# A change to a kernel

A Trainium2 kernel in raw Bass. Each change is traced through the code before it is run; then its result is given, and at the end why.

## The inputs

From the reference program:

~~~python
D_MODEL = 1024
BATCH = 1
SEQ = 512
DEPTH = 2
N_HEADS = 16
N_KV_GROUPS = 2
HEADS_PER_GROUP = N_HEADS // N_KV_GROUPS
HEAD_DIM = 64
N_KV_PARTS = 6
N_BRANCH = 3
L_CMP = 32
STRIDE_CMP = 16
L_SLC = 64
N_SEL = 16
WINDOW = 512
Q_CHUNK = 64
CONV_WIDTH = 31
FFN_HIDDEN = -(-(8 * D_MODEL) // (3 * 256)) * 256
EPS = 1e-6
NEG = -1e30
FORCE = 1e9
CHUNK = 64
N_MEM = 256
A_GROUPS = 4
A_GROUP_DIM = 128
A_WIDTH = A_GROUPS * A_GROUP_DIM
A_BLOCK = 128
FOX_HEADS = 8
FOX_HEAD_DIM = 64
FOX_WIDTH = FOX_HEADS * FOX_HEAD_DIM
Q_BLOCK = 128
POOL_WINDOWS = (2, 4, 8, 16)
POOL_GROUP_DIM = 128
POOL_WIDTH = len(POOL_WINDOWS) * POOL_GROUP_DIM
CONV_WIDTH_2 = 512
CONV_K = 3
MIX_WIDTH = 1024
EVEN_IN = 2 * A_WIDTH + 3 * FOX_WIDTH + FOX_HEADS
ODD_IN = POOL_WIDTH + 3 * CONV_WIDTH_2
XA_HEADS = 4
XA_HEAD_DIM = 128
XA_WIDTH = XA_HEADS * XA_HEAD_DIM
D_FF = -(-(8 * D_MODEL) // (3 * 256)) * 256
N_EVEN = (DEPTH + 1) // 2
N_ODD = DEPTH // 2
_drawn_inputs = setup_inputs
def setup_inputs(seed=0):
    out = dict(first_inputs(seed))
    for name, value in second_inputs(seed + 1).items():
        if name != "x":
            out[name + "_2"] = value
    return out
def setup_inputs(seed=0):
    import zlib
    import numpy as np
    out = dict(_drawn_inputs(seed))
    spreads = {}
    factors = {'a_ln_b': 2.719,
     'cmp_pos_k': 8.0,
     'b_norm': 3.994,
     'g_xa_2': 8.0,
     'g_mem_2': 5.565,
     'xa_gq_2': 8.0,
     'xa_gk_2': 8.0,
     'e_g_qn_2': 6.368,
     'e_g_kn_2': 5.733,
     'o_s_pool_2': 3.029}
    for name, (base, spread) in spreads.items():
        noise = np.random.default_rng([zlib.crc32(name.encode()), seed]).standard_normal(out[name].shape)
        drawn = base * np.exp(spread * noise) if base else spread * noise
        out[name] = __import__('jax').numpy.asarray(drawn.astype(out[name].dtype))
    for name, factor in factors.items():
        out[name] = (out[name] * factor).astype(out[name].dtype)
    return out
~~~

## The kernel

This version passes the check below. Parts that the changes do not touch are left out, as marked.

~~~python
from contextlib import ExitStack
import numpy as np
import concourse.bass as bass
from concourse import mybir
F32 = mybir.dt.float32
FR = mybir.dt.float32r
ALU = mybir.AluOpType
ACT = mybir.ActivationFunctionType
AXX = mybir.AxisListType.X
P = 128
S = 512
NT = S // P
# ... lines 13 to 16 left out
HALF = 64
# ... lines 18 to 21 left out
TAPS = 31
# ... lines 23 to 34 left out
RING_BANKS = 4
# ... lines 36 to 41 left out
AT = {}
# ... lines 43 to 51 left out
        self.sem, self.total = sem, 0
# ... lines 53 to 71 left out
        self.at = 16640
# ... lines 73 to 96 left out
        self.rstd_tok = self.place("rstd_tok", [P, NT])
# ... lines 98 to 104 left out
        self.banks_freed = self.flag("banks_freed")
        self.consts = self.flag("consts")
# ... lines 107 to 197 left out
        fn, mix, both = (slice(AT[n], AT[n] + KD) for n in ("final_norm", "g_mix", "fn_mix"))
# ... lines 199 to 215 left out
    def __init__(self, c, gain, norm=None):
        self.c, self.gain, self.norm = c, gain, norm
# ... lines 218 to 269 left out
        self.stat, self.root, self.done = c.flag("stat"), c.flag("root_s"), c.flag("rstd_s")
# ... lines 271 to 311 left out
class DoubleNorm(Norm):
# ... lines 313 to 316 left out
        self.stat, self.root, self.done = c.flag("stat"), c.flag("root_s"), c.flag("rstd_s")
        self.spread = c.flag("rstd_spread")
        self.stat0, self.root0, self.first = self.stat.reserve(1), self.root.reserve(2), self.done.reserve(6)
# ... lines 320 to 322 left out
        self.one, self.two = c.small[:, 240:240 + NT], c.small[:, 244:244 + NT]
# ... lines 324 to 338 left out
        for bank, r in ((self.BANK, self.one), (4, c.rstd_tok)):
# ... lines 340 to 350 left out
    def vector(self, dve):
# ... lines 352 to 356 left out
        dve.wait_ge(self.done.sem, self.first + 2)
        dve.tensor_tensor(self.two, self.two, self.one, ALU.mult).then_inc(self.done.sem, 1)
        dve.wait_ge(self.root.sem, self.root0 + 2)
        dve.reciprocal(c.rstd_tok[:], c.root_tok[:]).then_inc(self.done.sem, 1)
        dve.wait_ge(self.done.sem, self.first + 4)
        dve.tensor_tensor(c.rstd_tok[:], c.rstd_tok[:], self.one, ALU.mult).then_inc(self.done.sem, 1)
# ... lines 363 to 367 left out
        dve.wait_ge(self.done.sem, self.first + 6)
class Gated(Stage):
    def __init__(self, c, weights, pairs, source, norm, hidden=None, conv=None):
        self.c, self.weights, self.pairs, self.source, self.norm = c, weights, pairs, source, norm
        self.hidden, self.conv, self.taps = hidden, conv, None
        self.panel0, self.product0 = c.take_panels(2 * pairs), c.take_products(2 * pairs)
# ... lines 374 to 406 left out
    def scalar(self, act):
# ... lines 408 to 411 left out
        def four(i):
            for r in range(2):
# ... lines 414 to 423 left out
                if self.hidden:
                    act.wait_ge(self.made.sem, self.made0 + r + 1 + 2 * i)
                    c.nc.scalar.activation(self.hidden[0][:, bass.ds(2 * i + r, 1), :],
                                           c.up[:, r:r + 1, :], ACT.Copy).then_inc(self.high.sem, 1)
        repeat(act, self.pairs // 2, four, straight=bool(self.taps))
    def vector(self, dve):
# ... lines 430 to 433 left out
        def four(i):
            for r in range(2):
                dve.wait_ge(c.panels_used.sem, self.panel0 + 2 * r + 1 + 4 * i)
                bank = (self.product0 + 2 * r) % RING_BANKS
                dve.tensor_tensor(c.pre[:, r, :], c.psum[:, bank, :], c.rstd[:], ALU.mult).then_inc(
# ... lines 439 to 445 left out
                bank = (self.product0 + 2 * r + 1) % RING_BANKS
                dve.tensor_tensor(c.up[:, r, :], c.psum[:, bank, :], c.rstd[:], ALU.mult).then_inc(
# ... lines 448 to 464 left out
class Residual(Stage):
# ... lines 466 to 469 left out
        self.norm = c.last_norm
        self.per = KD * len(cuts) // pack
        self.panel0, self.product0 = c.take_panels(self.per), c.take_products(KD)
# ... lines 473 to 530 left out
    def gpsimd(self, pool):
# ... lines 532 to 534 left out
        pool.wait_ge(self.norm.stat.sem, self.norm.stat0 + 1)
# ... lines 536 to 557 left out
    def scalar(self, act):
        c = self.c
        def turn(i):
            for m in range(self.body):
                if self.gain:
                    at = bass.ds(self.body * i + m, 1)
                    act.wait_ge(c.banks_freed.sem, self.product0 + m + 1 + self.body * i)
                    c.nc.scalar.activation(c.xh[:, at, :], c.x[:, at, :], ACT.Copy,
                                           scale=c.col(self.gain[0], self.gain[1] + m + self.body * i)).then_inc(
                        self.high.sem, 1)
                if self.weighted:
                    after(act, self.w_summed, m + self.body * i)
                    act.activation(c.up[:, m % 2, :].rearrange("p (a n) -> p a n", a=1), c.x[:, at, :], ACT.Square,
                                   scale=c.col("final_norm", m + self.body * i)).then_inc(self.w_squared.sem, 1)
# ... lines 572 to 579 left out
    def vector(self, dve):
        c = self.c
        def turn(i):
            for m in range(self.body):
# ... lines 584 to 589 left out
                bank = (self.product0 + m) % RING_BANKS
# ... lines 591 to 653 left out
class Convolution(Stage):
# ... lines 655 to 708 left out
    def split_taps_high(self, act):
        c, first = self.c, AT["dw_w"] + 4 * TAPS
        act.activation(self.w_high[:], c.cols[:, first:first + 4 * TAPS], ACT.Copy).then_inc(self.w_rounded.sem, 1)
    def split_taps_low(self, dve):
        c, first = self.c, AT["dw_w"] + 4 * TAPS
# ... lines 714 to 716 left out
    def split_in_high(self, act, m):
        act.wait_ge(self.pads.sem, 1)
        act.wait_ge(self.source.made.sem, self.source.made0 + m + 1)
        act.activation(self.wide[0][:, m - 4, :], self.padded[:, m, :], ACT.Copy).then_inc(self.in_high.sem, 1)
# ... lines 721 to 724 left out
    def diagonals(self, act, count):
        c = self.c
        for _ in range(count):
# ... lines 728 to 735 left out
            act.activation(self.diag[:, 2 * at, :], c.sq["ident"][:], ACT.Copy,
                           scale=c.col("dw_w", m * TAPS + k)).then_inc(self.diags.sem, 1)
            act.activation(self.diag[:, 2 * at + 1, :], c.sq["ident"][:], ACT.Copy,
                           scale=self.w_low[:, (m - 4) * TAPS + k:(m - 4) * TAPS + k + 1]).then_inc(self.diags.sem, 1)
            self.next_diag += 1
    def vector(self, dve):
# ... lines 742 to 759 left out
        dve.reciprocal(self.rs[:], self.root[:]).then_inc(self.centred.sem, 1)
# ... lines 761 to 773 left out
    def scalar(self, act):
# ... lines 775 to 787 left out
        for m in range(KD + 1):
# ... lines 789 to 792 left out
            if m >= 1:
                act.wait_ge(self.silu_done.sem, m)
                act.activation(self.parts[0][:, m - 1, :], self.out[:, m - 1, :], ACT.Copy).then_inc(self.high.sem, 1)
    def tensor(self, pe):
        c = self.c
        pe.wait_ge(self.source.norm.done.sem, self.source.norm.done0 + 2)
        for n, (m, k) in enumerate(self.theirs):
            first, last = n == 0 or self.theirs[n - 1][0] != m, n + 1 == len(self.theirs) or self.theirs[n + 1][0] != m
# ... lines 801 to 829 left out
class Project(Stage):
    def __init__(self, c, weights, count, parts, source, norm, dest, scale=None, func=None, pad=0, first=0):
        self.c, self.weights, self.count, self.parts, self.source = c, weights, count, parts, source
        self.norm, self.dest, self.scale, self.func, self.pad, self.first = norm, dest, scale, func, pad, first
        self.panel0, self.product0 = c.take_panels(count), c.take_products(count)
# ... lines 835 to 874 left out
    def vector(self, dve):
        c = self.c
        dve.wait_ge(self.norm.done.sem, self.norm.done0 + 2)
        def four(i):
            for j in range(4):
                dve.wait_ge(c.panels_used.sem, self.panel0 + j + 1 + 4 * i)
                bank = (self.product0 + j) % RING_BANKS
# ... lines 882 to 886 left out
                else:
                    dve.tensor_tensor(d, c.psum[:, bank:bank + 1, :], r, ALU.mult).then_inc(c.banks_freed.sem, 1)
                c.ahead(c.split_low, dve, self.panel0, j, i, 4)
        repeat(dve, self.count // 4, four)
class ProjectTokens(Stage):
    def __init__(self, c, weights, parts, source, dest, tiles_=NT, norm=None, func=None):
        self.c, self.weights, self.parts, self.source = c, weights, parts, source
        self.dest, self.tiles, self.norm, self.func = dest, tiles_, norm, func
        self.panel0, self.product0 = c.take_panels(4), c.take_products(4)
# ... lines 896 to 925 left out
    def scalar(self, act):
# ... lines 927 to 929 left out
        for i in range(self.tiles):
            if self.func:
                act.wait_ge(c.banks_freed.sem, self.product0 + i + 1)
                act.activation(self.dest[:, i, :], self.dest[:, i, :], self.func).then_inc(self.acted.sem, 1)
# ... lines 934 to 939 left out
    def results(self, dve):
# ... lines 941 to 944 left out
        for i in range(self.tiles):
            bank = (self.product0 + i) % RING_BANKS
# ... lines 947 to 949 left out
            else:
                dve.tensor_copy(self.dest[:, i, :], c.psum[:, bank, :]).then_inc(c.banks_freed.sem, 1)
        if self.tiles < RING_BANKS:
            dve.wait_ge(c.banks_freed.sem, self.product0 + self.tiles)
            dve.sem_inc(c.banks_freed.sem, RING_BANKS - self.tiles)
class HeadSums:
# ... lines 956 to 960 left out
        self.squares, self.stat = c.flag("hn_square"), c.flag("hn_stat")
# ... lines 962 to 967 left out
    def tensor(self, pe):
        c = self.c
        for t in range(len(self.tiles)):
# ... lines 971 to 976 left out
            mm.then_inc(self.stat.sem, 1)
    def scalar(self, act):
        c, n = self.c, len(self.tiles)
        act.wait_ge(self.stat.sem, n)
        act.activation(self.r[:], c.psum[:, 7, 0:2 * NT * n], ACT.Sqrt, bias=c.eps[:]).then_inc(self.root.sem, 1)
    def vector(self, dve):
        dve.wait_ge(self.root.sem, 1)
        dve.reciprocal(self.r[:], self.r[:]).then_inc(self.done.sem, 1)
class KeysValues(Stage):
# ... lines 986 to 988 left out
        self.c, self.source, self.norm = c, source, norm
        self.panel0, self.product0 = c.take_panels(self.PARTS), c.take_products(self.PARTS)
# ... lines 991 to 997 left out
        self.written, self.cleared = c.flag("kv_written"), c.flag("v_cleared")
# ... lines 999 to 1028 left out
    def keep(self, act, keys):
        c = self.c
        act.wait_ge(keys.done.sem, 4)
        for b in range(2):
            act.wait_ge(self.turned.sem, b + 1)
            act.activation(self.values[:, b, :, :, HALF:2 * HALF],
                           c.psum[:, 6 + b, :].rearrange("p (t g n) -> p t g n", t=NT, g=2),
                           ACT.Copy).then_inc(self.copied.sem, 1)
    def clear(self, pool, keys):
        pool.wait_ge(keys.done.sem, 4)
        for k in range(2):
            pool.memset(self.values[:, :, :, :, 2 * HALF * k:2 * HALF * k + HALF].rearrange(
                "p b t g n -> p (b t g) n"), 0.0).then_inc(self.cleared.sem, 1)
    def scalar(self, act):
        c = self.c
        for j in range(self.PARTS):
            c.ahead(c.split_high, act, self.panel0, j, 0, self.PARTS)
            for m in (2 * j, 2 * j + 1):
                if m < KD:
                    act.activation(self.parts[0][:, m, :], c.x[:, m, :], ACT.Copy, scale=c.col("b_norm", m)).then_inc(
# ... lines 1049 to 1055 left out
    def vector(self, dve):
        c = self.c
        dve.wait_ge(self.norm.done.sem, self.norm.done0 + 2)
        for j in range(self.PARTS):
            dve.wait_ge(c.panels_used.sem, self.panel0 + j + 1)
            bank = c.psum[:, (self.product0 + j) % RING_BANKS, :]
            if j < 2:
                dve.tensor_tensor(self.cmp[:, j, :], bank, c.rstd[:], ALU.mult).then_inc(c.banks_freed.sem, 1)
            elif j % 2 == 0:
                b = j // 2 - 1
                for g in range(2):
                    own, other = slice(64 * g, 64 * g + 64), slice(64 - 64 * g, 128 - 64 * g)
                    dve.tensor_tensor(self.keys[own, 2 * b + g, :], bank[own], c.rstd[own, :], ALU.mult).then_inc(
                        self.written.sem, 1)
                    dve.tensor_tensor(self.keys[other, 2 * b + g, :], bank[own], c.rstd[own, :], ALU.mult).then_inc(
                        (c.banks_freed if g else self.written).sem, 1)
            else:
                b = j // 2 - 1
                dve.tensor_tensor(self.vt[:, b, :], bank, c.rstd[:], ALU.mult).then_inc(c.banks_freed.sem, 1)
# ... lines 1075 to 1080 left out
        dve.sem_inc(c.banks_freed.sem, 2)
class Compress(Stage):
# ... lines 1083 to 1095 left out
        self.loaded, self.cleared = c.flag("phi_loaded"), c.flag("cmp_cleared")
        self.blocked, self.hidden, self.silued = c.flag("blocked"), c.flag("phi_hidden"), c.flag("phi_silu")
        self.mapped, self.kept = c.flag("phi_mapped"), c.flag("cmp_kept")
    def gpsimd(self, pool):
# ... lines 1100 to 1105 left out
        pool.memset(self.kc[:], 0.0).then_inc(self.cleared.sem, 1)
        pool.memset(self.vc[:], 0.0).then_inc(self.cleared.sem, 1)
# ... lines 1108 to 1147 left out
    def keep(self, dve):
        c = self.c
        dve.wait_ge(self.cleared.sem, 2)
        dve.wait_ge(self.mapped.sem, 1)
        for g in range(2):
            for h, q in enumerate(self.HALVES):
                scale = c.cols[q, AT["k_scale"] + 4 * g:AT["k_scale"] + 4 * g + 4]
# ... lines 1155 to 1160 left out
        for g in range(2):
            for h in range(4):
                q = slice(32 * h, 32 * h + NCMP)
                dve.tensor_copy(self.vc[q, g, h * HALF:(h + 1) * HALF],
                                c.psum[q, 7 - 3 * g, h * HALF:(h + 1) * HALF]).then_inc(self.kept.sem, 1)
class Gates:
# ... lines 1167 to 1169 left out
        self.panel0, self.product0 = c.take_panels(1), c.take_products(1)
# ... lines 1171 to 1176 left out
    def product(self, pe):
        c = self.c
        ah, al = self.source.parts
        n, slot = self.panel0, self.panel0 % SLOTS
        after(pe, c.banks_freed, self.product0 - (RING_BANKS - 1))
        pe.wait_ge(c.weights_split.sem, n + 1)
        for k in range(KD):
            pe.wait_ge(self.source.ready.sem, self.source.ready0 + k + 1)
            w = slice(k * self.N, (k + 1) * self.N)
            mm = three(c.nc, c.psum[0:self.N, self.product0 % RING_BANKS, :], c.wh[:, slot, w], c.wl[:, slot, w],
                       ah[:, k, :], al[:, k, :], k == 0, k == KD - 1)
        mm.then_inc(c.panels_used.sem, 1)
# ... lines 1189 to 1201 left out
    def logits(self, dve):
# ... lines 1203 to 1208 left out
        dve.sem_inc(c.banks_freed.sem, 3)
# ... lines 1210 to 1214 left out
class CompressedAttention:
# ... lines 1216 to 1222 left out
        self.scored, self.exped, self.probs = c.flag("cs_scored"), c.flag("cs_exp"), c.flag("cs_prob")
# ... lines 1224 to 1248 left out
    def turn(self, pe, quad, bank):
        c, g = self.c, quad // 2
        pe.wait_ge(self.probs.sem, g + 1)
# ... lines 1252 to 1255 left out
    def copy(self, act, quad, bank):
        act.wait_ge(self.turned.sem, quad + 1)
        act.activation(self.pt[:, quad, :], self.c.psum[:, bank, :], ACT.Copy).then_inc(self.copied.sem, 1)
# ... lines 1259 to 1271 left out
    def add(self, dve, g):
        bank = 4 + 2 * g
# ... lines 1274 to 1291 left out
        self.link(dve, dve.tensor_scalar(self.small(3, g)[:, 0:8], self.small(3, g)[:, 0:8], c.col("seen"), None,
                                         ALU.mult))
    def scale(self, dve, g):
        dve.tensor_tensor(self.rows(g), self.rows(g), self.wide(3, g), ALU.mult).then_inc(self.probs.sem, 1)
class StackedKeys:
# ... lines 1297 to 1304 left out
    def round(self, act, k):
        act.wait_ge(self.kv.turned.sem, 2)
        act.activation(self.parts[0][k][:], self.keys[:, k, :], ACT.Copy).then_inc(self.high.sem, 1)
# ... lines 1308 to 1311 left out
class Queries(Stage):
    def __init__(self, c, kv, comp, gates, keys, norm):
        self.c, self.kv, self.comp, self.gates, self.keys, self.norm = c, kv, comp, gates, keys, norm
        self.panel0, self.product0 = c.take_panels(KD), c.take_products(KD)
# ... lines 1316 to 1333 left out
    def product(self, pe, j):
        c = self.c
        ah, al = self.kv.parts
        n, t = self.panel0 + j, self.product0 + j
        slot = n % SLOTS
        after(pe, c.banks_freed, t - (RING_BANKS - 1))
        pe.wait_ge(c.weights_split.sem, n + 1)
        for k in range(KD):
            w = slice(k * P, (k + 1) * P)
            mm = three(c.nc, c.psum[:, t % RING_BANKS, :], c.wh[:, slot, w], c.wl[:, slot, w], ah[:, k, :], al[:, k, :],
                       k == 0, k == KD - 1)
        mm.then_inc(c.panels_used.sem, 1)
# ... lines 1346 to 1363 left out
    def round(self, act, m):
        act.wait_ge(self.c.banks_freed.sem, self.product0 + m + 1)
        for h, own, _ in self.halves():
            act.activation(self.stacked[h][own, m, :], self.q[own, m, :], ACT.Copy).then_inc(self.high.sem, 1)
    def low(self, dve, m):
        for h, own, other in self.halves():
            dve.wait_ge(self.high.sem, 2 * m + h + 1)
            dve.tensor_tensor(self.stacked[h][other, m, :], self.q[own, m, :], self.stacked[h][own, m, :].bitcast(F32),
# ... lines 1372 to 1389 left out
    def vector(self, dve):
        c = self.c
        self.gates.logits(dve)
        for j in range(KD):
            dve.wait_ge(c.panels_used.sem, self.panel0 + j + 1)
            dve.scalar_tensor_tensor(self.q[:, j, :], c.psum[:, (self.product0 + j) % RING_BANKS, :],
# ... lines 1396 to 1410 left out
            if j == KD - 1:
                self.cmp.total(dve, 0)
                self.cmp.share(dve, 0)
                self.cmp.scale(dve, 0)
class BranchAttention(Stage):
    ROUNDS, SETS, TURNED, RING = 4 * KD, 3, 2, 8
    ORDER, LAID = (3, 2, 0, 1), (0, 1, 3, 2)
    LATE_TURNS = 9, 10
    TURN_LAG, OUT_LAG = 2, 3
    def __init__(self, c, queries, keys, kv, comp, gates):
        self.c, self.queries, self.keys, self.kv, self.comp, self.gates = c, queries, keys, kv, comp, gates
        self.cmp, self.distance = queries.cmp, queries.distance
        wide = [c.arena(f"probs{k}", 4 * k, [P, 1024]) for k in range(self.SETS)]
# ... lines 1424 to 1432 left out
        (self.scores, self.scored, self.probs, self.coef, self.scaled_wide, self.scaled, self.turned, self.copied,
         self.first, self.out, self.high, self.ready) = [c.flag(n) for n, _ in names]
# ... lines 1435 to 1440 left out
    def scored_at(self, n, i):
        return 4 * n + self.ORDER.index(i) + 1
# ... lines 1443 to 1448 left out
    def stat(self, k, n):
        at = 32 * k + 4 * (n % self.RING)
        return self.c.small[:, at:at + 4]
    def gpsimd(self, pool):
        for n in range(self.ROUNDS):
            for i in (3, 2):
                p = self.p[n % self.SETS][i]
                pool.wait_ge(self.coef.sem, 2 * n + 2)
                pool.tensor_scalar(p, p, self.stat(3, n)[:, i:i + 1], None, ALU.mult).then_inc(
                    self.scaled_wide.sem, 1)
# ... lines 1459 to 1477 left out
    def score(self, pe, n):
        c, h, b, pair = self.c, n % 2, self.branch(n), n // 4
# ... lines 1480 to 1482 left out
        for i in self.ORDER:
# ... lines 1484 to 1491 left out
    def turn(self, pe, n):
# ... lines 1493 to 1495 left out
        pe.wait_ge(self.scaled_wide.sem, 2 * n + 2)
        pe.wait_ge(self.scaled.sem, 2 * n + 2)
        for t in self.LAID:
            out = self.turn_bank(t)
            if t == 0:
                after(pe, self.first, n)
# ... lines 1502 to 1508 left out
    def weigh(self, pe, n):
        c, h, b, pair = self.c, n % 2, self.branch(n), n // 4
        g, window = pair // 4, slice(HALF - HALF * h, HALF - HALF * h + P)
        acc = c.psum[:, 6 + pair % 2, :]
        if n % 4 == 0:
            after(pe, self.ready, pair - 1)
            if n == 0:
                pe.wait_ge(self.kv.cleared.sem, 2)
# ... lines 1517 to 1521 left out
        for t in self.LAID:
            if t == 0:
                pe.wait_ge(self.first.sem, n + 1)
# ... lines 1525 to 1529 left out
    def scalar(self, act):
        act.preload_act_table(ACT.Exp)
        for s in range(self.ROUNDS + self.TURN_LAG):
# ... lines 1533 to 1537 left out
            if s < self.ROUNDS:
                for i in self.ORDER:
                    p = self.p[s % self.SETS][i]
                    act.wait_ge(self.scored.sem, self.scored_at(s, i))
                    act.activation(p, p, ACT.Exp, bias=self.stat(0, s)[:, i:i + 1], scale=-1.0,
                                   accum_out=self.stat(1, s)[:, i:i + 1]).then_inc(self.probs.sem, 1)
            n = s - self.TURN_LAG
            if n >= 0:
                for t in self.LAID[1:]:
                    act.wait_ge(self.turned.sem, 3 * n + {1: 2, 3: 2, 2: 3}[t])
                    after(act, self.out, n - self.TURNED + 1)
                    act.activation(self.pt[n % self.TURNED][t], self.turn_bank(t), ACT.Copy).then_inc(
# ... lines 1550 to 1556 left out
    def keep_high(self, act, pair):
        act.wait_ge(self.out.sem, 4 * pair + 4)
        act.activation(self.parts[0][:, pair, :], self.c.psum[:, 6 + pair % 2, :], ACT.Copy).then_inc(self.high.sem, 1)
    def vector(self, dve):
        c = self.c
        dve.wait_ge(self.cmp.probs.sem, 1)
        for s in range(self.ROUNDS + self.OUT_LAG):
            if s < self.ROUNDS:
                self.bias_and_max(dve, s)
            if 0 <= s - 1 < self.ROUNDS:
                n = s - 1
                dve.wait_ge(self.probs.sem, 4 * n + 4)
                dve.reciprocal(self.stat(2, n), self.stat(1, n)).then_inc(self.coef.sem, 1)
                dve.wait_ge(self.coef.sem, 2 * n + 1)
                column = (self.branch(n) + 1) * HEADS + self.head(n)
                dve.tensor_tensor(self.stat(3, n), self.stat(2, n), self.gates.gates[:, :, column], ALU.mult).then_inc(
                    self.coef.sem, 1)
                dve.wait_ge(self.coef.sem, 2 * n + 2)
                for i in (0, 1):
                    p = self.p[n % self.SETS][i]
                    dve.tensor_scalar(p, p, self.stat(3, n)[:, i:i + 1], None, ALU.mult).then_inc(self.scaled.sem, 1)
            n = s - self.TURN_LAG
            if 0 <= n < self.ROUNDS:
                dve.wait_ge(self.turned.sem, 3 * n + 1)
                after(dve, self.out, n - self.TURNED + 1)
                dve.tensor_copy(self.pt[n % self.TURNED][0], self.turn_bank(0)).then_inc(self.first.sem, 1)
# ... lines 1583 to 1589 left out
    def late(self, dve, s):
# ... lines 1591 to 1600 left out
        if s == 7:
            self.cmp.scale(dve, 1)
        if s == 4 or s == 8:
            self.queries.low(dve, KD - 2 + (s == 8))
    def bias_and_max(self, dve, n):
# ... lines 1606 to 1609 left out
        for i in self.ORDER:
            width = (i + 1) * P
            dve.wait_ge(self.scores.sem, 3 * n + {3: 1, 2: 2, 0: 2, 1: 3}[i])
            dve.tensor_tensor_reduce(self.p[n % self.SETS][i], self.score_bank(i), self.distance[:, S - width:S], -slope,
                                     BIG, ALU.add, ALU.min, self.stat(0, n)[:, i:i + 1]).then_inc(self.scored.sem, 1)
class FoxAttention(Stage):
    ROUNDS, PAIRS, SETS, TURNED, RING = FOX, FOX // 2, 3, 2, 8
    ORDER, LAID = (3, 2, 0, 1), (0, 1, 3, 2)
    TURN_LAG, OUT_LAG = 2, 3
    def __init__(self, c, q, k, head_sums, gains, values, forget, mask, parts):
        self.c, self.q, self.k, self.head_sums, self.gains = c, q, k, head_sums, gains
        self.queries = q, c.place("fox_q_second", [P, FOX // 2, S], offset=c.square_at)
        self.values, self.forget, self.projected = values, forget, None
# ... lines 1623 to 1625 left out
        wide = [c.arena(f"fox_probs{n}", 70 + 5 * n, [P, 1280]) for n in range(self.SETS)]
        self.p = [(w[:, 1152:1280], w[:, 896:1152], w[:, 512:896], w[:, 0:512]) for w in wide]
        first = c.place("fox_turned0", [P, 1280], offset=c.xl_at + 8 * 1024)
        second = (c.place("fox_turned1", [P, 768], offset=c.xl_at + 13 * 1024), c.arena("fox_turned2", 49, [P, 512]))
        self.pt = [(first[:, 0:512], first[:, 512:896], first[:, 896:1152], first[:, 1152:1280]),
                   (second[0][:, 0:512], second[1][:, 0:384], second[0][:, 512:768], second[1][:, 384:512])]
        self.steps = [z for pair in range(self.PAIRS) for z in ((pair, True), (pair, False))]
        r = self.ROUNDS
# ... lines 1634 to 1640 stand in the diff
         self.consts) = flags
        self.base = {f: f.reserve(count) for f, (_, count) in zip(flags, names)}
        self.ready0 = self.base[self.ready] - self.first_part
    def wait(self, eng, signal, value):
        eng.wait_ge(signal.sem, self.base[signal] + value)
    def scored_at(self, n, i):
        return 4 * n + self.ORDER.index(i) + 1
    def score_bank(self, i):
# ... lines 1649 to 1653 left out
    def stat(self, k, n):
        at = 32 * k + 4 * (n % self.RING)
        return self.c.small[:, at:at + 4]
    def gpsimd(self, pool):
        pool.wait_ge(self.head_sums.stat.sem, len(self.head_sums.tiles))
        pool.memset(self.queries[1][0:HALF, :, :].rearrange("p a n -> p (a n)"), 0.0).then_inc(self.cleared.sem, 1)
        self.wait(pool, self.cleared, 1)
        for pair in range(2):
            self.wait(pool, self.normed, 3 * pair + 2)
            pool.memset(self.q[HALF:P, pair, :], 0.0).then_inc(self.cleared.sem, 1)
        self.wait(pool, self.cleared, 3)
        pool.wait_ge(self.c.panels_used.sem, self.projected.panel0 + 4)
        pool.memset(self.values[:, :, :, 0:HALF].rearrange("p t h n -> p (t h) n"), 0.0).then_inc(self.cleared.sem, 1)
# ... lines 1667 to 1677 stand in the diff
                pool.tensor_scalar(p, p, self.stat(2, n)[:, i:i + 1], None, ALU.mult).then_inc(self.scaled_wide.sem, 1)
    def tensor(self, pe):
        for s in range(self.ROUNDS + self.OUT_LAG):
            if s < self.ROUNDS:
                self.score(pe, s)
            if s < 2:
                for j in (4 + 2 * s, 5 + 2 * s):
                    self.spread_norm(pe, j)
# ... lines 1686 to 1689 left out
    def spread_norm(self, pe, j):
        c = self.c
        self.wait(pe, self.wide, j + 1)
        if j >= 2:
            self.wait(pe, self.normed, 3 * (j // 2 - 1) + (2 if j % 2 == 0 else 3))
        for i in range(NT):
            mm = pe.transpose(c.psum[:, 6 + j % 2, i * P:(i + 1) * P], c.up[:, j % 2, i * P:(i + 1) * P],
                              c.sq["ident"][:])
        mm.then_inc(self.spread.sem, 1)
# ... lines 1699 to 1711 stand in the diff
                      skip_group_check=True)
            mm = pe.matmul(out[:, i * P:width], self.ident[:], self.mask[:], start=False, stop=True,
                           skip_group_check=True)
            if i != 2:
                mm.then_inc(self.scores.sem, 1)
    def turn(self, pe, n):
        c = self.c
        self.wait(pe, self.scaled_wide, 2 * n + 2)
        self.wait(pe, self.scaled, 2 * n + 2)
        for t in self.LAID:
            out = self.turn_bank(t)
            if n >= 1 and t == 0:
                self.wait(pe, self.first, n)
# ... lines 1725 to 1731 left out
    def weigh(self, pe, n):
        c, pair, h = self.c, n // 2, n % 2
        window = slice(HALF - HALF * h, HALF - HALF * h + P)
        acc = c.psum[:, 6 + pair % 2, :]
        if n == 0:
            self.wait(pe, self.normed, 12)
            self.wait(pe, self.cleared, 5)
        if h == 0 and pair >= 2:
            self.wait(pe, self.ready, pair - 1)
        for t in self.LAID:
            if t == 0:
                self.wait(pe, self.first, n + 1)
# ... lines 1744 to 1748 left out
    def round_constants(self, act):
        act.activation(self.ident[:], self.c.sq["ident"][:], ACT.Copy).then_inc(self.consts.sem, 1)
        act.activation(self.mask[:], self.mask_in[:], ACT.Copy).then_inc(self.consts.sem, 1)
    def widen(self, act, j):
        c, pair = self.c, j // 2
# ... lines 1754 to 1757 left out
        act.activation(c.up[:, j % 2, :].rearrange("p (h a) -> p h a", a=HALF), r.to_broadcast([P, 2 * NT, HALF]),
                       ACT.Copy).then_inc(self.wide.sem, 1)
    def scalar(self, act):
        c = self.c
        for s in range(self.ROUNDS + self.TURN_LAG):
# ... lines 1763 to 1765 left out
            if s == 4:
                c.ahead(c.split_high, act, self.projected.panel0, 3, 0, 4)
            if s < self.ROUNDS:
                for i in self.ORDER:
                    p = self.p[s % self.SETS][i]
                    self.wait(act, self.scored, self.scored_at(s, i))
                    act.activation(p, p, ACT.Exp, bias=self.stat(0, s)[:, i:i + 1], scale=-1.0,
                                   accum_out=self.stat(1, s)[:, i:i + 1]).then_inc(self.probs.sem, 1)
            n = s - self.TURN_LAG
            if n >= 0:
                for t in self.LAID[1:]:
# ... lines 1777 to 1779 left out
                    act.activation(self.pt[n % self.TURNED][t], self.turn_bank(t), ACT.Copy).then_inc(
# ... lines 1781 to 1785 left out
    def keep_high(self, act, pair):
        self.wait(act, self.out, 2 * pair + 2)
        act.activation(self.parts[0][:, self.first_part + pair, :], self.c.psum[:, 6 + pair % 2, :], ACT.Copy).then_inc(
            self.high.sem, 1)
    def norm(self, dve, j):
        c, pair, z = self.c, j // 2, self.q if j % 2 == 0 else self.k
        self.wait(dve, self.spread, j + 1)
        spread = c.psum[:, 6 + j % 2, :]
        if j % 2 == 1:
            dve.scalar_tensor_tensor(z[:, pair, :], z[:, pair, :], self.gains[1], spread, ALU.mult, ALU.mult).then_inc(
                self.normed.sem, 1)
            return
        for h in (1, 0):
            own = slice(HALF * h, HALF * h + HALF)
            dve.scalar_tensor_tensor(self.queries[h][own, pair, :], z[own, pair, :], self.gains[0][own, :],
                                     spread[own, :], ALU.mult, ALU.mult).then_inc(self.normed.sem, 1)
# ... lines 1802 to 1815 stand in the diff
                    dve.tensor_scalar(p, p, self.stat(2, n)[:, i:i + 1], None, ALU.mult).then_inc(self.scaled.sem, 1)
            if s < 2:
                for j in (4 + 2 * s, 5 + 2 * s):
                    self.norm(dve, j)
            n = s - self.TURN_LAG
            if 0 <= n < self.ROUNDS:
                self.wait(dve, self.turned, 3 * n + 1)
                if n >= self.TURNED:
                    self.wait(dve, self.out, n - self.TURNED + 1)
                dve.tensor_copy(self.pt[n % self.TURNED][0], self.turn_bank(0)).then_inc(self.first.sem, 1)
            n = s - self.OUT_LAG
            if n >= 0 and n % 2 == 1:
                pair = n // 2
                self.wait(dve, self.high, pair + 1)
# ... lines 1830 to 1835 stand in the diff
        if n >= self.SETS:
            self.wait(dve, self.turned, 3 * (n - self.SETS) + 3)
        for i in self.ORDER:
            width = (i + 1) * P
            self.wait(dve, self.scores, 3 * n + {3: 1, 2: 2, 0: 2, 1: 3}[i])
            dve.tensor_tensor_reduce(self.p[n % self.SETS][i], self.score_bank(i), self.forget.sums[:, n, 0:width], -1.0,
                                     BIG, ALU.add, ALU.min, self.stat(0, n)[:, i:i + 1]).then_inc(self.scored.sem, 1)
class Loads(Stage):
# ... lines 1844 to 1854 left out
class GateNorm(Stage):
    def __init__(self, c, loads, v, v_stage, gain):
        self.c, self.loads, self.v, self.vs, self.gain = c, loads, v, v_stage, gain
        names = ("sg_square", "sg_summed", "sg_root", "sg_ready")
        self.squared, self.summed, self.root, self.normed = [c.flag(n) for n in names]
        self.ms = c.small[:, 0:16]
        self.chain = c.flag("vector_chain")
    def scalar(self, act):
# ... lines 1863 to 1868 left out
        act.activation(self.ms, self.ms, ACT.Sqrt, bias=c.eps[:], scale=1.0 / P).then_inc(self.root.sem, 1)
    def vector(self, dve):
# ... lines 1871 to 1877 left out
        ch.link(dve.reciprocal(self.ms, self.ms))
        dve.wait_ge(self.loads.done.sem, self.loads.value())
        for i in range(NT):
            for g in range(4):
                v = self.v[:, i, g * P:(g + 1) * P]
                dve.scalar_tensor_tensor(v, v, self.ms[:, 4 * i + g:4 * i + g + 1], self.gain[:, g * P:(g + 1) * P],
                                         ALU.mult, ALU.mult).then_inc(self.normed.sem, 1)
class SpatialGate(Stage):
    BANKS = 4, 6, 7, 5
    def __init__(self, c, loads, u, v, u_stage, gate_norm, w, bias, parts):
        self.c, self.loads, self.u, self.v, self.us, self.normed = c, loads, u, v, u_stage, gate_norm.normed
# ... lines 1889 to 1893 left out
    def gpsimd(self, pool):
        pool.wait_ge(self.us.norm.stat.sem, self.us.norm.stat0 + 1)
        pool.wait_ge(self.loads.done.sem, self.loads.value())
        pool.memset(self.w[64:128, :, 0:64], 0.0).then_inc(self.masked.sem, 1)
    def scalar(self, act):
        c = self.c
        for g in range(4):
            act.wait_ge(self.made.sem, g + 1)
            act.activation(self.parts[0][:, g, :], c.up[:, g % 2, :], ACT.Copy).then_inc(self.high.sem, 1)
# ... lines 1903 to 1918 left out
    def tensor(self, pe):
        c = self.c
        pe.wait_ge(self.masked.sem, 1)
        pe.wait_ge(self.normed.sem, 16)
# ... lines 1923 to 1929 left out
class LogForget(Stage):
# ... lines 1931 to 1962 left out
    def logs(self, act):
# ... lines 1964 to 1967 left out
        act.activation(self.z[1], self.z[1], ACT.Exp, scale=-1.0).then_inc(self.exped.sem, 1)
# ... lines 1969 to 1975 left out
    def forget(self, dve):
# ... lines 1977 to 1980 left out
        for i in range(NT):
            t = slice(i * FOX, (i + 1) * FOX)
            dve.scalar_tensor_tensor(self.z[0][:, t], c.psum[:, 5, t], c.rstd_tok[:, i:i + 1], self.bf[:],
# ... lines 1984 to 1998 left out
class ForgetSums:
# ... lines 2000 to 2019 left out
    def keep(self, act):
        c, s = self.c, self.lf
        act.wait_ge(s.summed.sem, 1)
        act.activation(s.own[:], c.psum[:, 6, 0:NT * FOX].rearrange("p (i h) -> p i h", i=NT), ACT.Copy).then_inc(
            s.kept.sem, 1)
    def copies(self, act):
        c, s = self.c, self.lf
        s.free(act)
        for h in range(FOX):
            act.wait_ge(s.summed.sem, h + 2)
            act.activation(s.sums[:, h, :], c.psum[:, 4 + h % 2, :], ACT.Copy, scale=-1.0).then_inc(s.kept.sem, 1)
class FoxValues(ProjectTokens):
    def __init__(self, c, weights, source, dest, norm, gated, head_sums, forget_sums, attention):
        super().__init__(c, weights, (c.xh, c.xl), source, dest, norm=norm)
        self.gated, self.head_sums, self.forget_sums, self.attention = gated, head_sums, forget_sums, attention
        attention.projected = self
# ... lines 2036 to 2043 left out
    def spread_norms(self, pe, group):
        if group == 2:
            pe.wait_ge(self.head_sums.done.sem, 1)
        for j, at in enumerate((2, 3, 5, 7)):
            if group == at:
                self.attention.spread_norm(pe, j)
    def scalar(self, act):
# ... lines 2051 to 2056 left out
        self.forget_sums.copies(act)
        act.wait_ge(self.head_sums.done.sem, 1)
        self.attention.widen(act, 0)
        self.attention.widen(act, 1)
        c.ahead(c.split_high, act, self.panel0, 2, 0, 4)
        self.attention.widen(act, 2)
        self.attention.widen(act, 3)
# ... lines 2064 to 2072 stand in the diff
            c.ahead(c.split_low, dve, self.panel0, j, 0, 4)
        self.head_sums.vector(dve)
        self.attention.norm(dve, 0)
        self.attention.norm(dve, 1)
# ... lines 2077 to 2086 stand in the diff
    W = 16
    def __init__(self, c, loads, zc, project, inv, pads):
        self.c, self.loads, self.zc, self.project, self.inv, self.pads = c, loads, zc, project, inv, pads
        self.t = [c.arena(f"pool_t{k}", 74 + 2.5 * k, [P, self.W + S]) for k in range(2)]
        self.pooled = c.flag("pooled")
        self.chain = c.flag("vector_chain")
    def gpsimd(self, pool):
        pool.memset(self.t[0][:, 0:self.W], 0.0).then_inc(self.pads.sem, 1)
# ... lines 2095 to 2133 left out
class PoolParts(Stage):
# ... lines 2135 to 2145 left out
    def scalar(self, act):
        c = self.c
        for g in range(4):
            act.wait_ge(self.mapped.sem, g + 1)
            act.activation(self.parts[0][:, g, :], c.psum[:, 4 + g, :], ACT.Copy, scale=c.col("s_pool", g)
# ... lines 2151 to 2158 left out
class GateParts(Project):
    def __init__(self, c, source, norm, hgg, parts, pool_parts):
        super().__init__(c, "o_w_hgg", 4, (c.xh, c.xl), source, norm, hgg[:, 4:8, :], first=4)
# ... lines 2162 to 2164 left out
    def scalar(self, act):
        c = self.c
        for j in range(4):
            c.ahead(c.split_high, act, self.panel0, j, 0, 4)
            act.wait_ge(self.made.sem, j + 1)
            act.activation(self.out[0][:, 4 + j, :], self.hgg[:, 4 + j, :], ACT.Copy).then_inc(self.high.sem, 1)
    def vector(self, dve):
        c = self.c
        for j in range(4):
            dve.wait_ge(c.panels_used.sem, self.panel0 + j + 1)
            gb = self.hgg[:, 4 + j, :]
            dve.tensor_tensor(gb, c.psum[:, (self.product0 + j) % RING_BANKS, :], c.rstd[:], ALU.mult).then_inc(
# ... lines 2177 to 2194 left out
class Memory(Stage):
    def __init__(self, c, layer, wait, mixer):
# ... lines 2197 to 2204 left out
        (self.loaded, self.squared, self.summed, self.stat, self.root, self.normed, self.high,
         self.ready) = [c.flag(x) for x in names]
        self.s = [s.reserve(k) for s, k in ((self.loaded, 16), (self.squared, KD), (self.summed, KD + 1),
                                            (self.stat, 1), (self.root, 1), (self.normed, KD + 1), (self.high, KD),
# ... lines 2209 to 2221 left out
    def tensor(self, pe):
# ... lines 2223 to 2225 left out
        pe.matmul(c.psum[:, 6, 0:MEM], c.sq["mean"][:], self.sum[:], start=True, stop=True).then_inc(self.stat.sem, 1)
    def scalar(self, act):
        c = self.c
        act.wait_ge(self.stat.sem, self.s[3] + 1)
        act.activation(self.rs[:], c.psum[:, 6, 0:MEM], ACT.Sqrt, bias=c.eps[:]).then_inc(self.root.sem, 1)
        for k in range(KD):
            act.wait_ge(self.normed.sem, self.s[5] + k + 2)
            act.activation(self.parts[0][:, k, :], self.m[:, k, :], ACT.Copy).then_inc(self.high.sem, 1)
    def vector(self, dve):
        c = self.c
        dve.wait_ge(self.root.sem, self.s[4] + 1)
        dve.reciprocal(self.rs[:], self.rs[:]).then_inc(self.normed.sem, 1)
        dve.wait_ge(self.normed.sem, self.s[5] + 1)
        for k in range(KD):
            dve.scalar_tensor_tensor(self.m[:, k, :], self.m[:, k, :], c.col("g_mem", 8 * self.layer + k), self.rs[:],
                                     ALU.mult, ALU.mult).then_inc(self.normed.sem, 1)
# ... lines 2242 to 2245 left out
class MemoryKeys(Stage):
    def __init__(self, c, weights, mem, dest):
        self.c, self.weights, self.mem, self.dest = c, weights, mem, dest
        self.panel0, self.product0 = c.take_panels(4), c.take_products(4)
# ... lines 2250 to 2254 left out
    def tensor(self, pe):
        c = self.c
        ah, al = self.mem.parts
        for j in range(4):
            n, t = self.panel0 + j, self.product0 + j
            after(pe, c.banks_freed, t - (RING_BANKS - 1))
            pe.wait_ge(c.weights_split.sem, n + 1)
            for k in range(KD):
                pe.wait_ge(self.mem.ready.sem, self.mem.ready0 + k + 1)
                w = slice(k * P, (k + 1) * P)
                mm = three(c.nc, c.psum[:, t % RING_BANKS, 0:MEM], c.wh[:, n % SLOTS, w], c.wl[:, n % SLOTS, w],
# ... lines 2266 to 2270 left out
    def vector(self, dve):
        c = self.c
        for j in range(4):
            dve.wait_ge(c.panels_used.sem, self.panel0 + j + 1)
            dve.tensor_copy(self.dest[:, j, :], c.psum[:, (self.product0 + j) % RING_BANKS, 0:MEM]).then_inc(
                c.banks_freed.sem, 1)
            c.ahead(c.split_low, dve, self.panel0, j, 0, 4)
class MemoryAttention(Stage):
    SCALE = 1.0 / float(np.sqrt(P))
    SCORE_BANKS, TURN_BANK, OUT_BANK, SPREAD_BANK, STAT_BANK = (2, 6), 4, 0, 4, 7
    def __init__(self, c, layer, mem, queries, keys, values, parts):
        self.c, self.mem, self.queries, self.keys, self.values, self.parts = c, mem, queries, keys, values, parts
        self.layer, self.q, self.k = layer, queries.dest, keys.dest
        self.weights = f"xa_wv{layer}"
        self.panel0, self.product0 = c.take_panels(4), c.take_products(RING_BANKS)
        assert self.product0 % RING_BANKS == 0
        n = f"xa{layer}_"
        self.probs = [c.arena(n + f"p{k}", 56 + 4 * k, [P, NT, MEM]) for k in range(2)]
# ... lines 2289 to 2296 left out
        (self.squared, self.stat, self.root, self.inverse, self.spread, self.scaled, self.kept, self.scores,
         self.maxed, self.biased, self.exped, self.summed, self.probd, self.turned, self.copied, self.out, self.high,
         self.ready) = [c.flag(x) for x in names]
        counts = ((self.squared, 2 * XAH), (self.stat, 1), (self.root, 1), (self.inverse, 3), (self.spread, 2),
# ... lines 2301 to 2305 left out
    def wait(self, eng, signal, value):
        eng.wait_ge(signal.sem, self.base[signal] + value)
# ... lines 2308 to 2360 left out
    def key_sums(self, pe, h):
# ... lines 2362 to 2367 left out
        if h == XAH - 1:
            mm.then_inc(self.stat.sem, 1)
# ... lines 2370 to 2408 left out
    def scalar(self, act):
# ... lines 2410 to 2419 left out
        self.wait(act, self.stat, 1)
# ... lines 2421 to 2446 left out
    def copy(self, act, h):
# ... lines 2448 to 2451 left out
        act.activation(self.pt[h % 2][:], c.psum[:, self.TURN_BANK:self.TURN_BANK + 2, :], ACT.Copy).then_inc(
            self.copied.sem, 1)
    def keep_high(self, act, h):
        self.wait(act, self.out, h + 1)
        act.activation(self.parts[0][:, h, :], self.c.psum[:, self.OUT_BANK + h % 2, :], ACT.Copy).then_inc(
            self.high.sem, 1)
    def vector(self, dve):
# ... lines 2459 to 2464 left out
        dve.reciprocal(self.r[:], self.r[:]).then_inc(self.inverse.sem, 1)
# ... lines 2466 to 2493 left out
        dve.sem_inc(c.banks_freed.sem, 1)
        self.low(dve, 3)
        self.wait(dve, self.ready, 4)
        dve.sem_inc(c.banks_freed.sem, RING_BANKS - 1)
    def maximum(self, dve, h):
        bank = self.SCORE_BANKS[h % 2]
# ... lines 2500 to 2505 left out
    def share(self, dve, h):
        self.wait(dve, self.exped, h + 1)
        dve.reciprocal(self.stats(3, h), self.stats(2, h)).then_inc(self.summed.sem, 1)
# ... lines 2509 to 2525 left out
    def feed_forward(w_in, w_out, source, norm, gain, last=False, weighted=False):
# ... lines 2527 to 2533 left out
        norm = add(Norm(c, res))
# ... lines 2535 to 2548 left out
    norm = add(Norm(c, start))
# ... lines 2550 to 2555 left out
    norm = add(Norm(c, res))
    res = feed_forward("ffn_in0", "ffn_out0", res, norm, ("kv_norm", 0))
    norm = add(Norm(c, res))
# ... lines 2559 to 2566 left out
    norm = add(Norm(c, res))
    res = start = feed_forward("ffn_in1", "ffn_out1", res, norm, ("fn_mix", 0), weighted=True)
    norm = add(DoubleNorm(c, res))
# ... lines 2570 to 2605 left out
    res, norm = memory_attention(0, lambda pool: pool.wait_ge(att.ready.sem, fox_done), "e_w_out", parts, att)
    res = feed_forward("ffn2_in0", "ffn2_out0", res, norm, ("g_mix", KD))
    norm = add(Norm(c, res))
# ... lines 2609 to 2625 left out
    res, norm = memory_attention(1, lambda pool: pool.wait_ge(pc.ready.sem, 8), "o_w_out", parts, pc)
# ... lines 2627 to 2692 left out
    arrays, slopes, seen = constants()
# ... lines 2694 to 2753 left out
~~~

## The check

Each version is built for the chip and then run in the instruction-level simulator with its race detector on. The run must end, and the outputs must be finite and agree with the reference within bounds. A version can fail by a data race, a semaphore race, a deadlock, NaN or inf, wrong values, a read of memory that it has not written, or a refusal by the build. The simulator fills memory that was never written with NaN and refuses most reads of bytes that still belong to an earlier tile. The race detector takes semaphore waits and drains, with what follows from them, as order. Queue order serves between TensorE's matmuls and transposes, except in the row-tile case below; on another engine it does not order a compute instruction's write after an earlier compute instruction's read, whatever the distance. It also counts as data races, when nothing orders them, two engines on one PSUM bank and 32-partition quadrant, reads included; two matmuls from different row tiles of one tiling mode into one bank and quadrant; and two Pool instructions in which different Q7 cores both read or both write the same 16 partitions, the cores being counted from each operand's start partition. A wait on an engine's compute instruction covers its earlier compute instructions. Most reads of SBUF or PSUM bytes last written under another tensor's name are refused, padding included.

## Change 1, to the kernel above

~~~diff
--- before.py
+++ after.py
@@ -1634,7 +1634,7 @@
         names = (("at_scores", 3 * r), ("at_scored", 4 * r), ("at_probs", 4 * r), ("at_coef", r), ("at_fox", 2 * r),
                  ("at_staged", 2 * r), ("at_turned", 3 * r), ("at_copied", 3 * r), ("at_added", r), ("at_out", r),
                  ("o_high", self.PAIRS), ("o_ready", self.PAIRS), ("hn_wide", 8), ("hn_spread", 8), ("hn_done", 12),
-                 ("v_cleared", 7), ("v_copied", 2))
+                 ("v_cleared", 7), ("v_copied", 3))
         flags = [c.flag(n) for n, _ in names]
         (self.scores, self.scored, self.probs, self.coef, self.scaled_wide, self.scaled, self.turned, self.copied,
          self.first, self.out, self.high, self.ready, self.wide, self.spread, self.normed, self.cleared,
@@ -1667,11 +1667,12 @@
         pool.memset(self.values[:, :, :, 2 * HALF:].rearrange("p t h n -> p (t h) n"), 0.0).then_inc(
             self.cleared.sem, 1)
         self.wait(pool, self.cleared, 5)
-        for pair in range(2, 4):
-            self.wait(pool, self.normed, 3 * pair + 2)
-            pool.memset(self.q[HALF:P, pair, :], 0.0).then_inc(self.cleared.sem, 1)
-        self.wait(pool, self.cleared, 7)
         for n in range(self.ROUNDS):
+            if n < 2:
+                pair = 2 + n
+                self.wait(pool, self.normed, 3 * pair + 2)
+                pool.memset(self.q[HALF:P, pair, :], 0.0).then_inc(self.cleared.sem, 1)
+                self.wait(pool, self.cleared, 6 + n)
             for i in (3, 2):
                 p = self.p[n % self.SETS][i]
                 self.wait(pool, self.coef, n + 1)
@@ -1699,13 +1700,14 @@
     def score(self, pe, n):
         pair, h = n // 2, n % 2
         if n == 0:
-            self.wait(pe, self.consts, 2)
-            pe.wait_ge(self.c.banks_freed.sem, self.projected.product0 + 4)
+            self.wait(pe, self.consts, 3)
         if h == 0:
             self.wait(pe, self.normed, 3 * pair + 3)
             self.wait(pe, self.cleared, (2, 3, 6, 7)[pair])
         for i in self.ORDER:
             out, t, width = self.score_bank(i), slice(i * P, (i + 1) * P), (i + 1) * P
+            if n == 0 and i == self.ORDER[1]:
+                pe.wait_ge(self.c.banks_freed.sem, self.projected.product0 + 4)
             if n >= 1 and i != 0:
                 self.wait(pe, self.scored, self.scored_at(n - 1, {3: 3, 2: 0, 1: 1}[i]))
             pe.matmul(out, self.queries[h][:, pair, t], self.k[:, pair, 0:width], start=True, stop=False,
@@ -1802,14 +1804,18 @@
     def vector(self, dve):
         c = self.c
         for s in range(self.ROUNDS + self.OUT_LAG):
+            n = s - 1
+            if n == 0:
+                self.invert(dve, n)
             if s < self.ROUNDS:
                 self.score_and_max(dve, s)
+            if s == 0:
+                self.norm(dve, 3)
             if s == 5:
                 c.ahead(c.split_low, dve, self.projected.panel0, 3, 0, 4)
-            n = s - 1
             if 0 <= n < self.ROUNDS:
-                self.wait(dve, self.probs, 4 * n + 4)
-                dve.reciprocal(self.stat(2, n), self.stat(1, n)).then_inc(self.coef.sem, 1)
+                if n > 0:
+                    self.invert(dve, n)
                 self.wait(dve, self.coef, n + 1)
                 for i in (0, 1):
                     p = self.p[n % self.SETS][i]
@@ -1830,6 +1836,9 @@
                 dve.tensor_tensor(self.parts[1][:, self.first_part + pair, :], c.psum[:, 6 + pair % 2, :],
                                   self.parts[0][:, self.first_part + pair, :].bitcast(F32), ALU.subtract).then_inc(
                     self.ready.sem, 1)
+    def invert(self, dve, n):
+        self.wait(dve, self.probs, 4 * n + 4)
+        dve.reciprocal(self.stat(2, n), self.stat(1, n)).then_inc(self.coef.sem, 1)
     def score_and_max(self, dve, n):
         if n == 0:
             dve.wait_ge(self.forget.kept.sem, FOX + 1)
@@ -2064,9 +2073,13 @@
         self.attention.round_constants(act)
         act.preload_act_table(ACT.Exp)
         act.wait_ge(c.panels_used.sem, self.panel0 + 4)
-        for i in (1, 3):
-            act.activation(self.dest[:, i, :, HALF:2 * HALF], self.product(i), ACT.Copy,
-                           scale=c.rstd_tok[:, i:i + 1]).then_inc(c.banks_freed.sem, 1)
+        attention, first, other = self.attention, -self.product0 % RING_BANKS, (3 - self.product0) % RING_BANKS
+        act.activation(self.dest[:, first, :, HALF:2 * HALF], self.product(first), ACT.Copy,
+                       scale=c.rstd_tok[:, first:first + 1]).then_inc(attention.consts.sem, 1)
+        act.activation(self.dest[:, other, :, HALF:2 * HALF], self.product(other), ACT.Copy,
+                       scale=c.rstd_tok[:, other:other + 1]).then_inc(c.banks_freed.sem, 1)
+        attention.wait(act, attention.consts, 3)
+        act.sem_inc(c.banks_freed.sem, 1)
     def vector(self, dve):
         c = self.c
         for j in range(2):
@@ -2077,10 +2090,10 @@
         c.ahead(c.split_low, dve, self.panel0, 2, 0, 4)
         self.attention.norm(dve, 2)
         dve.wait_ge(c.panels_used.sem, self.panel0 + 4)
-        for i in (0, 2):
+        for bank in (1, 2):
+            i = (bank - self.product0) % RING_BANKS
             dve.tensor_scalar(self.dest[:, i, :, HALF:2 * HALF], self.product(i), c.rstd_tok[:, i:i + 1], None,
                               ALU.mult).then_inc(c.banks_freed.sem, 1)
-        self.attention.norm(dve, 3)
     def product(self, i):
         return self.c.psum[:, (self.product0 + i) % RING_BANKS, :].rearrange("p (h n) -> p h n", h=FOX)
 class PoolMeans(Stage):
~~~

### Trace

1. The hunks in order.
- H1: the reserve of `consts` ("v_copied") goes from 2 to 3.
- H2 (Pool): the memsets of `q[HALF:P, pair]` for pairs 2 and 3 move into rounds n = 0, 1; they wait `normed` 8, 11 and then `cleared` 6, 7.
- H3 (PE `score`): at n = 0 it waits `consts` 3; the `banks_freed` wait moves in front of `i == ORDER[1]` = 2.
- H4 (DVE): `invert(0)` moves ahead of `score_and_max(1)`; `norm(3)` arrives after `score_and_max(0)`.
- H5: `invert` is defined, with the same wait and reciprocal.
- H6 (ACT, FoxValues): evacuates banks 0 and 3; the first increments `consts`; then a wait and a `sem_inc` on `banks_freed`.
- H7 (DVE, FoxValues): evacuates banks 1 and 2; `norm(3)` is removed.

2. Evacuation indices. `product(i)` reads bank `(product0 + i) % 4`. `-self.product0 % RING_BANKS` parses as `(-product0) % 4`, giving bank 0. `other` gives bank 3; DVE takes banks 1 and 2. The four i values cover 0..3 once each, and the scale column follows i. ACT and DVE read different banks, both behind `panels_used >= panel0 + 4`. Operand kinds are unchanged. The values written are the same as before.

3. Counts. `consts`: 2 from `round_constants`, 1 from the bank-0 copy, total 3, equal to the reserve. All come from ACT, in a strict FIFO queue, so value 3 is met only by the bank-0 copy. `banks_freed`: DVE 2, ACT copy 1, `sem_inc` 1, total 4 as before. The `sem_inc` runs on the sequencer; the Trainium skill ("PSUM — Partial Sum Buffer") warns that a sequencer increment can fire before an earlier engine instruction completes. The line `attention.wait(act, attention.consts, 3)` covers the bank-0 copy, and the bank-3 copy carries its own increment. So `product0 + 4` still means that all four banks were read. Is an intermediate value waited on? The visible wait is `product0 + 4`; the old code already mixed ACT and DVE increments, and the next stage's ring waits come after attention.

4. First score matmuls. With n = 0, i = 3, PE writes `score_bank(3)` after `consts` 3 alone, while ACT may read bank 3 and DVE banks 1 and 2. This is ordered only if `score_bank(3)` is bank 0. The body of `score_bank` is left out. The printed lines order a write to bank 0 behind its reader. For i = 2, 0, 1 the `banks_freed` wait precedes the matmul. That wait also covers DVE's earlier instructions and ACT's copies into `dest` for `weigh`.

5. What did the old `banks_freed` wait give the i = 3 matmul besides the bank? It reads `queries[0][:, 0, 384:512]` and `k[:, 0, 0:512]`, covered by `normed` 3 and `cleared` 2, which remain. `ident` and `mask` are covered by `consts`. Nothing is lost.

6. Deadlock on DVE and PE. `normed` counts: norm(0) 1–2, norm(1) 3, norm(2) 4–5, norm(3) 6, norm(4) 7–8, norm(5) 9, norm(6) 10–11, norm(7) 12. The new DVE order is `score_and_max(0)`, norm(3), norm(4), norm(5), so the numbering holds. PE runs score(0) (needs `normed` 3, `cleared` 2), then `spread_norm(4)` (needs `normed` 3·1+2 = 5, met in FoxValues), then `spread_norm(5)` (needs 6, from norm(3)). norm(3) needs `spread` 4, issued in FoxValues behind `normed` 3, and follows `score_and_max(0)`, which needs only score(0). No cycle. score(1) has h = 1 and pair 0. score(2) waits `normed` 6 and `cleared` 3. `spread_norm(5)` overwrites bank 7 only after norm(3) has read it.

7. Pool before the loop. The pair-1 memset waits `normed` 5 (norm(2)) and clears `q`, which norm(3) does not touch (it uses `k`). `cleared` reaches 5 as before.

8. Pool loop by hand. n = 0: wait `normed` 8, memset, `cleared` 6, wait `coef` 1, two scalings. n = 1: wait `normed` 11, memset, `cleared` 7, wait `coef` 2. norm(4) runs at DVE s = 0 and needs `spread` 5, which needs `wide` 5 from ACT. norm(6) runs at DVE s = 1 after `invert(0)` and needs `spread_norm(6)` at PE s = 1; no Pool result of the loop is needed for either, since turn(0) comes at a later s. The old code waited `normed` 11 before any scaling, a stricter order that completed. `cleared` 6 and 7 still mean pairs 2 and 3, matching `(2, 3, 6, 7)[pair]`.

9. Pool neighbours. The memset starts at partition 64; the scalings start at partition 0. After a memset, `self.wait(pool, self.cleared, 6 + n)` orders the following scalings. At n = 1 the memset now follows the two scalings of round 0 with only `normed` 11 between. Is it ordered? On DVE, `invert(0)` increments `coef` 1, later norm(6) gives 11; Pool's scalings of round 0 do not precede norm(6) by any wait. So the memset of `q[64:128, 3]` is unordered with the round-0 scalings of `p`. The bytes differ, so there is no ordinary hazard.

10. The Q7 rule of the check. Cores are counted from each operand's start partition. The scalings write partitions 64–79 of `p` with core 4; the memset, starting at 64, writes partitions 64–79 with core 0. Different cores write the same 16 partitions in two Pool instructions with no semaphore between them. The rule as stated names partitions, and covers two reads as well, so it does not depend on a byte hazard. The Trainium skill ("GPSIMD Engine Reference") states that consecutive Pool instructions are no barrier between cores. The passing code guards each change of start partition inside `FoxAttention.gpsimd`, on disjoint buffers: `cleared` 1 between the `queries[1][0:HALF]` memset and the `q[HALF:P]` memsets, `cleared` 3 before the `values` memsets, `cleared` 5 after them, `cleared` 7 before the scalings. The new loop has no wait on `scaled_wide` 2 before the pair-3 memset. At n = 0 the preceding wait is `cleared` 5, so that trip is closed.

11. Indirect order for step 10? `normed` 11 follows norm(6), which follows `spread_norm(6)`, which waits `wide` 7 and `normed` 8. On PE it precedes turn(0), and turn is the only printed waiter on `scaled_wide` in `FoxAttention`. ACT's widen(6) placement is left out. ACT sees Pool's round-0 scalings only behind PE's turn(0), which follows `spread_norm(6)` on PE if turn lags by `TURN_LAG` = 2. No printed path joins the two.

12. `invert(0)` before `score_and_max(1)`: it waits `probs` 4 from ACT s = 0, which needs `scored` of round 0. `score_and_max(1)` writes `stat(0,1)` and `p[1]`, disjoint from `stat(2,0)`. For n > 0 the order is unchanged. norm(3) follows reduces on other buffers and other banks.

13. Weighing. Counts, values and progress close. The bank-0 shortcut rests on an unseen line, but its printed ordering is consistent. The one open fault is the pair-3 memset on Pool, unordered after the round-0 scalings with a different core on partitions 64–127. It occurs on every schedule. The forecast is a data race.

Verdict before the run: it fails with a data race (chance of passing: 30 in 100).

### Result

The version failed with a data race.

~~~text
RaceCondition: Serialization hazard (Pool instruction with Q7 core 4 writing SBUF partitions 64-79 then Pool instruction with Q7 core 0 writing SBUF partitions 64-79): the earlier instruction is Pool instruction #188 and engine Pool is only synchronized with Pool instructions through #186 when the current instruction issues; two Q7 cores both reading, or both writing, the same 16 SBUF partitions at the same time can corrupt data and hang the Pool engine (seen on trn2 hardware). Make the Pool engine wait for the earlier instruction's completion before it issues the current one.
Earlier instruction:
I-1740 :  PL TensorScalarPtr wait:S[at_coef]>=65 out=[dt.float32@fox_probs0_144_set+512:[[1280, 128], [1, 384]]] in=[dt.float32@fox_probs0_144_set+512:[[1280, 128], [1, 384]], dt.float32@small_65_set+66:[[256, 128], [1, 1]]] op0=AluOpType.mult reverse0=False op1=AluOpType.bypass reverse1=False apply_transpose=False is_tensor_scalar_addr=False is_scalar_tensor_tensor=False is_tensor_tensor_scan=False negate_second_output=False  update:S[at_fox]++1
Current instruction:
I-1742 :  PL Memset wait:S[hn_done]>=11 out=[dt.float32@fox_qk_132_set+263680:[[4096, 64], [1, 512]]] mode=Const constant=0  update:S[v_cleared]++1
~~~

## Trying a fix

Steps 9 to 11 found it. I-1740 is the round-0 scaling of 384 columns, i = 2, Pool #188, on core 4; I-1742 is the pair-3 memset from partition 64, on core 0, waiting only `hn_done` 11. Pool is known finished through #186. The memset needs `scaled_wide` 2 first.

~~~diff
--- before.py
+++ after.py
@@ -1671,4 +1671,6 @@
             if n < 2:
                 pair = 2 + n
+                if n == 1:
+                    self.wait(pool, self.scaled_wide, 2)
                 self.wait(pool, self.normed, 3 * pair + 2)
                 pool.memset(self.q[HALF:P, pair, :], 0.0).then_inc(self.cleared.sem, 1)
~~~

Both round-0 scalings increment `scaled_wide`, so value 2 means that they have completed before the memset issues. `cleared` 5 already guards the pair-2 memset, and `cleared` 6 and 7 guard the scalings behind each memset. The scalings need only `coef` 1, so the wait closes no cycle; no reserve changes. What remains is that the first fault hid another, chiefly at the left-out `score_bank`, whose entry 3 must be bank 0. Chance of passing: 80 in 100.

The patched version passed the check.

The pass confirms that waiting on `scaled_wide` 2 removes the reported race and that the wait does not deadlock; no run tested the change's other hunks alone, and the patched version was not run on a chip. It cures the fault, giving up the overlap of the pair-3 memset with the round-0 scalings. The forecast's "The scalings need only `coef` 1" is too narrow: Pool first waits `normed` 8 and `cleared` 6, neither of which needs a scaling. No other printed place needs mending.

## Why change 1 failed

The check's statement gives the rule: two Pool instructions in which different Q7 cores both read or both write the same 16 partitions need order between them, from a wait that covers the first one's completion or an explicit drain, even on different tensors. Here both write. In the earlier kernel both memsets ran before any scaling, closed by `self.wait(pool, self.cleared, 7)`. The message reports possible corruption and Pool hangs seen on trn2 hardware, so the fault is one that a chip can meet; this kernel was not run on one.

The trace in hindsight. Steps 9 and 10 decided it, and they hold. Step 6 is wrong that `score_and_max(0)` needs only score(0): it also waits `forget.kept` `FOX + 1`. ACT completes that count in `forget_sums.copies`, which it issues before `widen(0)`, so the step's finding of no cycle is not changed. Step 4 rested on the left-out body of `score_bank`; step 11 rested on left-out lines for `widen` and on the turn lag. The patched version adds only the Pool wait and keeps the `consts` 3 shortcut, the `sem_inc` and the moved `norm(3)` and `invert(0)`. Its pass settles those doubts for the checker, not for the chip. The trace named no second fault, and the run showed none.

To carry over. When a Pool instruction is moved among other Pool instructions, compare the start partitions of its operands, on every loop trip, with those of each Pool instruction whose completion is not already ordered against it, adjacent or not. Where different Q7 cores would both read or both write the same 16 partitions, look for a wait or an explicit drain that covers the earlier instruction's completion, directly or through other engines, even if the tensors differ.
